# A change to a kernel

A Trainium2 kernel in Tile. Each change is traced through the code before it is run; then its result is given, and at the end why.

## The inputs

From the reference program:

~~~python
D_MODEL = 1024
BATCH = 1
SEQ = 256
DEPTH = 2
CHUNK = 64
N_MIXERS = 3
ALPHA = (2.0 * DEPTH) ** 0.25
BETA = (8.0 * DEPTH) ** -0.25
LN_EPS = 1e-5
RMS_EPS = 1e-6
SC_WIDTH = 3
MLA_HEADS = 8
QK_NOPE = 128
QK_ROPE = 64
V_HEAD = 128
Q_LORA = 3 * D_MODEL // 8
KV_LORA = D_MODEL // 4
ROPE_THETA = 10000.0
Q_BLOCK = 128
CONF_WIDTH = 31
D_FF = 4 * D_MODEL
N_A = len(range(0, DEPTH, N_MIXERS))
N_B = len(range(1, DEPTH, N_MIXERS))
N_C = len(range(2, DEPTH, N_MIXERS))
N_A_LAYERS = DEPTH // 2
N_B_LAYERS = DEPTH - N_A_LAYERS
EPS = 1e-6
D_RNN = D_MODEL
RG_HEADS = 4
RG_BLOCK = D_RNN // RG_HEADS
CONV_W = 4
RG_C = 8.0
HEAD_DIM = 128
N_HEADS = D_MODEL // HEAD_DIM
D_ATT = N_HEADS * HEAD_DIM
MOBA_BLOCK = 256
MOBA_TOPK = 3
Q_CHUNK = 16
NEG_INF = -1e30
_drawn_inputs = setup_inputs
def setup_inputs(seed=0):
    out = dict(first_inputs(seed))
    for name, value in second_inputs(seed + 1).items():
        if name != "x":
            out[name + "_2"] = value
    return out
def setup_inputs(seed=0):
    import zlib
    import numpy as np
    out = dict(_drawn_inputs(seed))
    spreads = {}
    factors = {'mla_g_q': 8.0,
     'mla_g_kv': 8.0,
     'mla_w_uk': 2.856,
     'norm_g_2': 8.0,
     'rg_conv_b_2': 7.553,
     'rg_b_a_2': 8.0,
     'rg_b_x_2': 8.0,
     'kv_norm_g_2': 8.0,
     'kv_mod_b_2': 8.0,
     'final_norm_g_2': 2.82}
    for name, (base, spread) in spreads.items():
        noise = np.random.default_rng([zlib.crc32(name.encode()), seed]).standard_normal(out[name].shape)
        drawn = base * np.exp(spread * noise) if base else spread * noise
        out[name] = jnp.asarray(drawn.astype(out[name].dtype))
    for name, factor in factors.items():
        out[name] = (out[name] * factor).astype(out[name].dtype)
    return out
~~~

## The kernel

This version passes the check below.

~~~python
import math
from contextlib import ExitStack
import concourse.bass as bass
import concourse.tile as tile
from concourse import mybir
from concourse.masks import make_identity
F32 = mybir.dt.float32
F32R = mybir.dt.float32r
BF16 = mybir.dt.bfloat16
AF = mybir.ActivationFunctionType
ALU = mybir.AluOpType
AX = mybir.AxisListType
PSUM = bass.MemoryType.PSUM
DRAM = bass.MemoryType.DRAM
P = 128
D = 1024
SEQ = 256
NF = 16
ALPHA = 4.0 ** 0.25
LN_EPS = 1e-5
RMS_EPS = 1e-6
MLA_SCALE = 192.0 ** -0.5
ATT_SCALE = 128.0 ** -0.5
RAW = 3
RING = 4
R_MIX, R_FF, R_NORM, R_KVN, R_FIN, R_MLA, R_MODB = 0, 4, 8, 10, 11, 12, 13
V_SH0, V_SC0, V_G0, V_KSH, V_KSC, V_SH1, V_SC1, V_G1 = range(8)
MOD_NORM = {V_SC0: R_NORM, V_KSC: R_KVN, V_SC1: R_NORM + 1}
def block_kernel(ctx, tc, d, out):
    nc = tc.nc
    PE, ACT, DVE, POOL = nc.tensor, nc.scalar, nc.vector, nc.gpsimd
    per = ctx.enter_context(tc.tile_pool(name="per", bufs=1))
    ring = ctx.enter_context(tc.tile_pool(name="ring", bufs=RING))
    psa = ctx.enter_context(tc.tile_pool(name="psa", bufs=4, space=PSUM))
    psm = ctx.enter_context(tc.tile_pool(name="psm", bufs=4, space=PSUM))
    drp = ctx.enter_context(tc.tile_pool(name="drp", bufs=1, space=DRAM))
    def bank(shape):
        return psm.tile(shape, F32, name="mm", tag="mm")
    entries = []
    index = {}
    def add(name, ap):
        index[name] = len([e for e in entries if e[0] == "w"])
        entries.append(("w", ap, name))
    def add_mod(v, q):
        entries.append(("m", d["mods"][v, q], (v, q)))
    mods = [(v, q) for v in range(8) for q in range(4)]
    def add_ff(layer):
        mine = mods[16 * layer:16 * layer + 16]
        for j in range(NF):
            add(f"f1_{layer}_{j}", d["ffa"][layer, j])
            if j >= 2:
                add(f"f2_{layer}_{j - 2}", d["ffb"][layer, j - 2])
                add_mod(*mine.pop(0))
                if j in (5, 9):
                    add_mod(*mine.pop(0))
        add(f"f2_{layer}_{NF - 2}", d["ffb"][layer, NF - 2])
        add(f"f2_{layer}_{NF - 1}", d["ffb"][layer, NF - 1])
    for p in range(4):
        for i, s in enumerate("chb"):
            if s == "b" and p in (1, 2):
                add(f"so{p - 1}", d["sc_out"][p - 1])
            add(f"s{s}{p}", d["sc_in"][3 * p + i])
    add("so2", d["sc_out"][2])
    add("so3", d["sc_out"][3])
    add_ff(0)
    add("mC", d["mla_c"])
    add("mA0", d["mla_a"][0])
    add("mA1", d["mla_a"][1])
    add("mP0", d["mla_p"][0])
    add("mQ", d["mla_q"])
    for p in range(1, 4):
        add(f"mP{p}", d["mla_p"][p])
        if p >= 2:
            add(f"mO{p - 2}", d["mla_o"][p - 2])
    add("mO2", d["mla_o"][2])
    add("mO3", d["mla_o"][3])
    add_ff(1)
    add("ru0", d["rg_in"][0])
    add("rg0", d["rg_in"][4])
    for h in range(1, 4):
        add(f"ru{h}", d["rg_in"][h])
        add(f"rx{h - 1}", d["rg_gate"][h - 1])
        if h >= 2:
            add(f"ro{h - 2}", d["rg_out"][h - 2])
        add(f"rg{h}", d["rg_in"][4 + h])
    add("rx3", d["rg_gate"][3])
    add("ro2", d["rg_out"][2])
    add("ro3", d["rg_out"][3])
    for p in range(4):
        for s, src, o in (("v", "w_kv", 4), ("k", "w_kv", 0), ("q", "att_in", 0), ("g", "att_in", 4)):
            add(f"a{s}{p}", d[src][o + p])
        if p:
            add(f"ao{p - 1}", d["att_out"][p - 1])
    add("ao3", d["att_out"][3])
    st = dict(dma=0, prep=0, wprep=0, freed=0)
    raws, ready = {}, {}
    freed_names = set()
    order = [e[2] for e in entries if e[0] == "w"]
    pend = []
    accs = {}
    def issue_dma(parts=1):
        i = st["dma"]
        if i >= len(entries):
            return
        st["dma"] += 1
        ap = entries[i][1]
        w = ap.shape[1]
        t = ring.tile([P, 2048], F32, name="raw", tag="raw", bufs=RAW)
        for k in range(parts):
            s = slice(k * w // parts, (k + 1) * w // parts)
            nc.sync.dma_start(t[:, s], ap[:, s])
        raws[i] = t
    def pieces(w):
        if w <= 1024:
            return [(0, w)]
        return [(0, w // 2), (w // 2, w)]
    def split(hi, lo, src):
        ACT.activation(hi, src, AF.Copy)
        DVE.tensor_tensor(lo, src, hi.bitcast(F32), ALU.subtract)
    def process():
        i = st["prep"]
        kind, ap, info = entries[i]
        w = ap.shape[1]
        if kind == "w":
            n = st["wprep"]
            if n >= RING and order[n - RING] not in freed_names:
                return None
            hi = ring.tile([P, 2048], F32R, name="whi", tag="whi")
            lo = ring.tile([P, 2048], F32R, name="wlo", tag="wlo")
            t = raws.pop(i)
            ps = pieces(w) if n > 0 else [(k * w // 4, (k + 1) * w // 4) for k in range(4)]
            for a, b in ps:
                split(hi[:, a:b], lo[:, a:b], t[:, a:b])
            ready[info] = (hi, lo)
            st["wprep"] += 1
        else:
            mod_part(raws.pop(i), *info)
        st["prep"] += 1
        issue_dma()
        return kind
    def pump(n=1):
        while n > 0 and st["prep"] < len(entries):
            k = process()
            if k is None:
                return
            if k == "w":
                n -= 1
        flush_mods()
    def get(name):
        while name not in ready:
            if process() is None:
                raise RuntimeError(f"{name} is used before a slot of the ring is free: {list(ready)}")
        return ready[name]
    def use(name, kt):
        hi, lo = get(name)
        w = entries_w[name]
        return (hi[:, :w].rearrange("p (k c) -> p k c", k=kt), lo[:, :w].rearrange("p (k c) -> p k c", k=kt))
    entries_w = {e[2]: e[1].shape[1] for e in entries if e[0] == "w"}
    def free(*names):
        for n in names:
            ready.pop(n)
            freed_names.add(n)
    x = [per.tile([P, D], F32, name=f"x{t}") for t in range(2)]
    a0 = [per.tile([P, 8, SEQ], F32R, name=f"a0{s}") for s in "hl"]
    cols = per.tile([P, 8, 12], F32, name="cols")
    ident = per.tile([P, P], F32, name="ident")
    identb = per.tile([P, P], BF16, name="identb")
    masks = per.tile([P, 2, P], BF16, name="masks")
    ones = per.tile([P, P], F32R, name="ones")
    cs = per.tile([P, 8], F32, name="cs")
    sp4 = per.tile([P, 8], F32, name="sp4")
    mhalf = per.tile([P, 1], F32, name="mhalf")
    POOL.memset(mhalf, -0.5)
    scratch = drp.tile([8, D], F32, name="scratch")
    def small(n=1):
        return per.tile([P, n], F32, name=f"small{n}", tag=f"small{n}", bufs=12)
    rowt = {}
    def load_row(key, src):
        t = per.tile([P, D], F32, name="row", tag="row", bufs=5)
        POOL.dma_start(t, src.partition_broadcast(P))
        rowt[key] = t
    def const_row(r):
        load_row(("c", r), d["rows"][r])
    def mod_row(v):
        load_row(("v", v), scratch[v])
    def mm_ws(ps, W, mov, nk):
        for n in range(2):
            c = slice(n * P, n * P + P)
            for k in range(nk):
                wh, wl = W[0][:, k, c], W[1][:, k, c]
                PE.matmul(ps[:, n, :], wh, mov[0][:, k, :], start=k == 0, stop=False)
                PE.matmul(ps[:, n, :], wh, mov[1][:, k, :], start=False, stop=False)
                PE.matmul(ps[:, n, :], wl, mov[0][:, k, :], start=False, stop=k == nk - 1)
    def mm_as(ps, W, sta, t, nk, k0=0, start=True, stop=True):
        s = slice(t * P, t * P + P)
        for k in range(nk):
            f, e = start and k == 0, stop and k == nk - 1
            ah, al = sta[0][:, k0 + k, s], sta[1][:, k0 + k, s]
            PE.matmul(ps, ah, W[0][:, k, :], start=f, stop=False)
            PE.matmul(ps, ah, W[1][:, k, :], start=False, stop=False)
            PE.matmul(ps, al, W[0][:, k, :], start=False, stop=e)
    def new_acc():
        return [[psa.tile([P, 512], F32, name="acc", tag="acc") for n in range(2)] for t in range(2)]
    def mm_out(acc, t, name, src, first, last):
        W = use(name, 2)
        s = slice(t * P, t * P + P)
        for k in range(2):
            f, e = first and k == 0, last and k == 1
            ah, al = src[0][:, k, s], src[1][:, k, s]
            for n in range(2):
                c = slice(n * 512, n * 512 + 512)
                PE.matmul(acc[t][n], ah, W[0][:, k, c], start=f, stop=False)
                PE.matmul(acc[t][n], ah, W[1][:, k, c], start=False, stop=False)
            for n in range(2):
                c = slice(n * 512, n * 512 + 512)
                PE.matmul(acc[t][n], al, W[0][:, k, c], start=False, stop=e)
    def transposed(src, dst, t, n):
        ps = bank([P, 4, P])
        for i in range(4):
            PE.transpose(ps[:, i, :], src[:, i * P:(i + 1) * P], ident)
        s = slice(t * P, t * P + P)
        split(dst[0][:, 4 * n:4 * n + 4, s], dst[1][:, 4 * n:4 * n + 4, s], ps)
    def ln_a(t, acc, g, b):
        sta = per.tile([P, 2, 6], F32, name="bnst", tag="bnst", bufs=2)
        mv, rs = small(2), small()
        for n in range(2):
            s = slice(n * 512, n * 512 + 512)
            DVE.scalar_tensor_tensor(x[t][:, s], x[t][:, s], ALPHA, acc[t][n], ALU.mult, ALU.add)
            DVE.bn_stats(sta[:, n, :], x[t][:, s])
        DVE.bn_aggr(mv, sta)
        POOL.tensor_scalar(rs, mv[:, 1:2], LN_EPS, None, ALU.add)
        POOL.tensor_tensor(rs, rs, mhalf, ALU.pow)
        for n in range(2):
            s = slice(n * 512, n * 512 + 512)
            DVE.scalar_tensor_tensor(x[t][:, s], x[t][:, s], mv[:, 0:1], g[:, s], ALU.subtract, ALU.mult)
        for n in range(2):
            s = slice(n * 512, n * 512 + 512)
            DVE.scalar_tensor_tensor(x[t][:, s], x[t][:, s], rs, b[:, s], ALU.mult, ALU.add)
    def ln_b(t, dst):
        for n in range(2):
            transposed(x[t][:, n * 512:n * 512 + 512], dst, t, n)
    def rstd_of(ss, n):
        ms, rs = small(), small()
        DVE.tensor_scalar(ms, ss[:, 0:1], 1.0 / n, RMS_EPS, ALU.mult, ALU.add)
        if ss.shape[1] == 2:
            DVE.scalar_tensor_tensor(ms, ss[:, 1:2], 1.0 / n, ms, ALU.mult, ALU.add)
        POOL.tensor_tensor(rs, ms, mhalf, ALU.pow)
        return rs
    def rms_x(t, wf):
        ss = small(2)
        for n in range(2):
            junk = wf()
            ACT.activation(junk, x[t][:, n * 512:n * 512 + 512], AF.Square, accum_out=ss[:, n:n + 1])
        return rstd_of(ss, D)
    def modulated(t, rs, G, B, wf):
        hs = []
        for n in range(2):
            s = slice(n * 512, n * 512 + 512)
            h = wf()
            DVE.scalar_tensor_tensor(h, x[t][:, s], rs, G[:, s], ALU.mult, ALU.mult)
            DVE.tensor_tensor(h, h, B[:, s], ALU.add)
            hs.append(h)
        return hs
    def mod_part(raw, v, q):
        if q == 0:
            accs[v] = ff_env["acc"]()
        acc = accs[v]
        for i in range(2):
            k = 2 * q + i
            w = raw[:, i * D:(i + 1) * D]
            if k == 0:
                DVE.tensor_scalar(acc, w, cs[:, 0:1], None, ALU.mult)
            else:
                DVE.scalar_tensor_tensor(acc, w, cs[:, k:k + 1], acc, ALU.mult, ALU.add)
        if q == 3:
            pend.append([0, v, None])
    ff_env = {}
    def flush_mods():
        for e in list(pend):
            age, v, hl = e
            env = ff_env
            if age == 0:
                acc = accs.pop(v)
                e[2] = []
                for n in range(2):
                    hi, lo = env["mh"](), env["ml"]()
                    split(hi, lo, acc[:, n * 512:n * 512 + 512])
                    bt = env["wf"]()
                    nc.sync.dma_start(bt[0:1, :], d["rows"][R_MODB + v:R_MODB + v + 1, n * 512:n * 512 + 512])
                    gt = None
                    if v in MOD_NORM:
                        gt = env["wf"]()
                        r = MOD_NORM[v]
                        nc.sync.dma_start(gt[0:1, :], d["rows"][r:r + 1, n * 512:n * 512 + 512])
                    e[2].append((hi, lo, bt, gt))
            elif age == 2:
                for n in range(2):
                    hi, lo, bt, gt = hl[n]
                    ps = bank([P, 512])
                    PE.matmul(ps, ones, hi, start=True, stop=False)
                    PE.matmul(ps, ones, lo, start=False, stop=True)
                    DVE.tensor_tensor(bt[0:1, :], bt[0:1, :], ps[0:1, :], ALU.add)
                    if gt is not None:
                        DVE.scalar_tensor_tensor(bt[0:1, :], bt[0:1, :], 1.0, gt[0:1, :], ALU.add, ALU.mult)
                    nc.sync.dma_start(scratch[v:v + 1, n * 512:n * 512 + 512], bt[0:1, :])
                pend.remove(e)
            e[0] += 1
    nc.scalar.dma_start(cols, d["cols"])
    with tc.tile_pool(name="start", bufs=1) as sp:
        xT = sp.tile([P, 8, SEQ], F32, name="xT")
        i0 = entries[0][1]
        t0 = ring.tile([P, 2048], F32, name="raw", tag="raw", bufs=RAW)
        for k in range(4):
            nc.scalar.dma_start(xT[:, 2 * k:2 * k + 2, :], d["xT"][:, 2 * k:2 * k + 2, :])
            nc.sync.dma_start(t0[:, 512 * k:512 * k + 512], i0[:, 512 * k:512 * k + 512])
        raws[0] = t0
        st["dma"] = 1
        for _ in range(RAW - 1):
            issue_dma()
        make_identity(nc, ident)
        whi = ring.tile([P, 2048], F32R, name="whi", tag="whi")
        wlo = ring.tile([P, 2048], F32R, name="wlo", tag="wlo")
        for k in range(4):
            s = slice(2 * k, 2 * k + 2)
            split(a0[0][:, s, :], a0[1][:, s, :], xT[:, s, :])
            c = slice(512 * k, 512 * k + 512)
            split(whi[:, c], wlo[:, c], t0[:, c])
    ready[order[0]] = (whi, wlo)
    raws.pop(0)
    st["prep"] = 1
    st["wprep"] = 1
    issue_dma()
    pump(RING - 1)
    for t in range(2):
        nc.scalar.dma_start(x[t], d["x"][t])
    DVE.tensor_copy(identb, ident)
    of = per.tile([P, P], F32, name="of")
    POOL.memset(of, 1.0)
    DVE.tensor_copy(ones, of)
    maskf = per.tile([P, 2, P], F32, name="maskf")
    nc.scalar.dma_start(maskf, d["masks"])
    DVE.tensor_copy(masks, maskf)
    for r in range(4):
        const_row(R_MIX + r if r < 2 else R_FF + r - 2)
    tiny = ctx.enter_context(tc.tile_pool(name="tiny", bufs=1))
    ACT.activation(cs, cols[:, :, 11], AF.Sigmoid)
    DVE.tensor_tensor(cs, cs, cols[:, :, 11], ALU.mult)
    lam = cols[:, :, 10]
    e_, z_, q_, s_, m_ = (tiny.tile([P, 8], F32, name=f"tiny{i}") for i in range(5))
    DVE.scalar_tensor_tensor(z_, lam, -1.0, lam, ALU.mult, ALU.min)
    POOL.memset(e_, math.e)
    POOL.tensor_tensor(e_, e_, z_, ALU.pow)
    DVE.tensor_scalar(z_, e_, 2.0, None, ALU.add)
    DVE.reciprocal(z_, z_)
    DVE.tensor_tensor(z_, z_, e_, ALU.mult)
    DVE.tensor_tensor(q_, z_, z_, ALU.mult)
    DVE.memset(s_, 1.0 / 19)
    for n in range(17, 0, -2):
        DVE.tensor_tensor(s_, s_, q_, ALU.mult)
        DVE.tensor_scalar(s_, s_, 1.0 / n, None, ALU.add)
    DVE.tensor_tensor(s_, s_, z_, ALU.mult)
    DVE.tensor_scalar(m_, lam, -1.0, 0.0, ALU.mult, ALU.max)
    DVE.scalar_tensor_tensor(sp4, s_, 2.0, m_, ALU.mult, ALU.add)
    DVE.tensor_scalar(sp4, sp4, 4.0, None, ALU.mult)
    def phase(es, nwf, **tags):
        pool = es.enter_context(tc.tile_pool(name="ph", bufs=1))
        def wf(shape=(P, 512)):
            return pool.tile(list(shape), F32, name="wf", tag="wf", bufs=nwf)
        def mk(tag, bufs):
            def f():
                return pool.tile([P, 512], F32R, name=tag, tag=tag, bufs=bufs)
            return f
        return pool, wf, {k: mk(k, b) for k, b in tags.items()}
    def hl(f):
        return [f["oh"](), f["ol"]()]
    def v3(t):
        return t.rearrange("p (a b) -> p a b", a=2)
    def pair(f, h, l):
        return [v3(f[h]()), v3(f[l]())]
    def finish(acc, names, srcs, first, after0):
        for i in range(2):
            mm_out(acc, 0, names[i], srcs[i], first and i == 0, i == 1)
        after0()
        for i in range(2):
            mm_out(acc, 1, names[i], srcs[i], first and i == 0, i == 1)
        free(*names)
    def hybrid_t(names, movs, t, wf):
        ps = bank([P, 512])
        for i, nm in enumerate(names):
            mm_as(ps[:, 256 * i:256 * i + 256], use(nm, 8), movs[i], t, 8)
        s = wf()
        ACT.activation(s, ps, AF.Copy)
        return s
    def hybrid_T(ss):
        out_ = []
        for i in range(2):
            ps = bank([P, 2, SEQ])
            for t in range(2):
                for n in range(2):
                    PE.transpose(ps[:, n, t * P:(t + 1) * P], ss[t][:, 256 * i + n * P:256 * i + n * P + P], ident)
            out_.append(ps)
        return out_
    def feed_forward(layer, acc_prev, env, ln_rows, start_ln):
        wf, f = env["wf"], env["f"]
        def relu2(ps):
            r, h = wf(), wf()
            hh = pair(f, "oh", "ol")
            ACT.activation(r, ps.rearrange("p a b -> p (a b)"), AF.Relu)
            DVE.tensor_tensor(h, r, r, ALU.mult)
            ACT.activation(hh[0].rearrange("p a b -> p (a b)"), r, AF.Square)
            DVE.tensor_tensor(hh[1].rearrange("p a b -> p (a b)"), h,
                              hh[0].rearrange("p a b -> p (a b)").bitcast(F32), ALU.subtract)
            return hh
        nm = [f"f1_{layer}_0", f"f1_{layer}_1"]
        start_ln(0)
        s0 = hybrid_t(nm, [a0, a0], 0, wf)
        start_ln(1)
        s1 = hybrid_t(nm, [a0, a0], 1, wf)
        free(*nm)
        pump(2)
        hid = {}
        acc = None
        for j in range(2, NF):
            ps = bank([P, 2, SEQ])
            mm_ws(ps, use(f"f1_{layer}_{j}", 8), a0, 8)
            free(f"f1_{layer}_{j}")
            if j == 2:
                pT = hybrid_T([s0, s1])
                hid[0] = relu2(pT[0])
                hid[1] = relu2(pT[1])
            hid[j] = relu2(ps)
            pump()
            if acc is None:
                acc = new_acc()
            nm2 = f"f2_{layer}_{j - 2}"
            for t in range(2):
                mm_out(acc, t, nm2, hid[j - 2], j == 2, False)
            del hid[j - 2]
            free(nm2)
            pump()
        return acc, [f"f2_{layer}_{NF - 2}", f"f2_{layer}_{NF - 1}"], [hid[NF - 2], hid[NF - 1]]
    def scores(qT, kT, mask, pe=None):
        banks = []
        for hh in range(2):
            ps = bank([P, 2, SEQ])
            for t in range(2):
                s = slice(t * P, t * P + P)
                o = ps[:, t, :]
                ql, qh = qT[1][:, hh, s], qT[0][:, hh, s]
                PE.matmul(o, qh, kT[0][:, hh, :], start=True, stop=False)
                PE.matmul(o, qh, kT[1][:, hh, :], start=False, stop=False)
                PE.matmul(o, ql, kT[0][:, hh, :], start=False, stop=False)
                if pe is not None:
                    qp, kp, pr = pe
                    r = slice(hh * 64, hh * 64 + 64)
                    PE.matmul(o, qp[0][r, pr, s], kp[0][r, :], start=False, stop=False)
                    PE.matmul(o, qp[0][r, pr, s], kp[1][r, :], start=False, stop=False)
                    PE.matmul(o, qp[1][r, pr, s], kp[0][r, :], start=False, stop=False)
                PE.matmul(o[:, s], identb, mask, start=False, stop=True)
            banks.append(ps)
        return banks
    def softmax(banks, scale, wf):
        res = []
        for hh in range(2):
            mx, nm, sm, rc = small(2), small(2), small(2), small(2)
            ps = banks[hh]
            for t in range(2):
                DVE.reduce_max(mx[:, t:t + 1], ps[:, t, :P * (t + 1)], axis=AX.X)
            DVE.tensor_scalar(nm, mx, -scale, None, ALU.mult)
            p = wf()
            for t in range(2):
                ACT.activation(p[:, P * t:P * t + P * (t + 1)], ps[:, t, :P * (t + 1)], AF.Exp,
                               bias=nm[:, t:t + 1], scale=scale, accum_out=sm[:, t:t + 1])
            res.append((p, sm, rc))
        for p, sm, rc in res:
            DVE.reciprocal(rc, sm)
            for t in range(2):
                s = slice(P * t, P * t + P * (t + 1))
                DVE.tensor_scalar(p[:, s], p[:, s], rc[:, t:t + 1], None, ALU.mult)
        return [r[0] for r in res]
    def attend(ps_, pts, vt):
        for hh in range(2):
            p = ps_[hh]
            pb = bank([P, 3, P])
            for i, c in enumerate((256, 0, 128)):
                PE.transpose(pb[:, i, :], p[:, c:c + P], ident)
            split(pts[hh][0][:, 1:4, :], pts[hh][1][:, 1:4, :], pb)
        o = bank([P, 2, SEQ])
        for hh in range(2):
            c = slice(hh * P, hh * P + P)
            for k in range(2):
                m = slice(2 - 2 * k, 4 - 2 * k)
                vh, vl = vt[0][:, k, c], vt[1][:, k, c]
                PE.matmul(o[:, hh, :], vh, pts[hh][0][:, m, :], start=k == 0, stop=False)
                PE.matmul(o[:, hh, :], vh, pts[hh][1][:, m, :], start=False, stop=False)
                PE.matmul(o[:, hh, :], vl, pts[hh][0][:, m, :], start=False, stop=k == 1)
        return o
    def prob_tiles(pool):
        pts = []
        for hh in range(2):
            pr = [pool.tile([P, 4, P], F32R, name=f"pt{hh}{s}") for s in "hl"]
            for t in pr:
                DVE.tensor_copy(t[:, 0, :], zero)
            pts.append(pr)
        return pts
    zero = per.tile([P, P], F32, name="zero")
    POOL.memset(zero, 0.0)
    es = ExitStack()
    pool, wf, f = phase(es, 10, oh=3, ol=3, mh=2, ml=2)
    ff_env.update(wf=wf, f=f, mh=f["mh"], ml=f["ml"],
                  acc=lambda: pool.tile([P, D], F32, name="macc", tag="macc", bufs=2))
    chp = [pool.tile([P, 2, SEQ + 2], F32, name=f"chp{i}") for i in range(2)]
    for t in chp:
        POOL.memset(t, 0.0)
    gs = {}
    acc = new_acc()
    for p in range(4):
        pc = bank([P, 2, SEQ])
        mm_ws(pc, use(f"sc{p}", 8), a0, 8)
        free(f"sc{p}")
        c_sb = wf()
        ACT.activation(c_sb, pc.rearrange("p a b -> p (a b)"), AF.Copy)
        pump()
        ph = bank([P, 2, SEQ])
        mm_ws(ph, use(f"sh{p}", 8), a0, 8)
        free(f"sh{p}")
        ch = chp[p % 2]
        DVE.tensor_tensor(ch[:, :, 2:], v3(c_sb), ph, ALU.mult)
        cv = v3(wf())
        for i in range(2):
            j = 2 * p + i
            DVE.tensor_scalar(cv[:, i, :], ch[:, i, 2:258], cols[:, j, 2:3], None, ALU.mult)
            DVE.scalar_tensor_tensor(cv[:, i, :], ch[:, i, 1:257], cols[:, j, 1:2], cv[:, i, :], ALU.mult, ALU.add)
            DVE.scalar_tensor_tensor(cv[:, i, :], ch[:, i, 0:256], cols[:, j, 0:1], cv[:, i, :], ALU.mult, ALU.add)
        pump()
        if p in (1, 2):
            for t in range(2):
                mm_out(acc, t, f"so{p - 1}", gs[p - 1], p == 1, False)
            free(f"so{p - 1}")
            pump()
        pb = bank([P, 2, SEQ])
        mm_ws(pb, use(f"sb{p}", 8), a0, 8)
        free(f"sb{p}")
        g = v3(wf())
        DVE.tensor_tensor(g, cv, pb, ALU.mult)
        gs[p] = pair(f, "oh", "ol")
        split(gs[p][0], gs[p][1], g)
        pump()
    def lnrows(base, i):
        return rowt[("c", base + 2 * i)], rowt[("c", base + 2 * i + 1)]
    def ln_start(acc, g, b):
        def run(t):
            if t == 0:
                ln_b(0, a0)
                ln_a(1, acc, g, b)
            else:
                ln_b(1, a0)
        return run
    g, b = lnrows(R_MIX, 0)
    finish(acc, ["so2", "so3"], [gs[2], gs[3]], False, lambda: ln_a(0, acc, g, b))
    acc2, names, srcs = feed_forward(0, acc, ff_env, None, ln_start(acc, g, b))
    const_row(R_MIX + 2)
    const_row(R_MIX + 3)
    g2, b2 = lnrows(R_FF, 0)
    finish(acc2, names, srcs, False, lambda: ln_a(0, acc2, g2, b2))
    while pend:
        flush_mods()
    ln_b(0, a0)
    pump(1)
    ln_a(1, acc2, g2, b2)
    es.close()
    es = ExitStack()
    pool, wf, f = phase(es, 8, qh=1, ql=1, kh=1, kl=1, vh=2, vl=2, oh=2, ol=2)
    a1 = [pool.tile([P, 8, SEQ], F32R, name=f"a1{s}") for s in "hl"]
    rope = pool.tile([P, 2, 2, 64], F32, name="rope")
    nc.sync.dma_start(rope, d["rope"])
    gq = pool.tile([P, 640], F32, name="gq")
    POOL.dma_start(gq, d["rows"][R_MLA, 0:640].partition_broadcast(P))
    pts = prob_tiles(pool)
    def down_c(t):
        pc = bank([P, 256])
        mm_as(pc, use("mC", 8), a0, t, 8)
        return pc
    def down_a(t):
        pa = bank([P, 448])
        mm_as(pa, use("mA0", 4), a0, t, 4, 0, True, False)
        mm_as(pa, use("mA1", 4), a0, t, 4, 4, False, True)
        return pa
    def norm_c(t, pc):
        ss, n = small(), wf()
        ACT.activation(n[:, :256], pc, AF.Square, accum_out=ss)
        rs = rstd_of(ss, 256)
        DVE.scalar_tensor_tensor(n[:, :256], pc, rs, gq[:, 384:640], ALU.mult, ALU.mult)
        return n
    def norm_a(t, pa):
        ss, n, m = small(), wf(), wf()
        ACT.activation(n[:, :384], pa[:, :384], AF.Square, accum_out=ss)
        rs = rstd_of(ss, 384)
        kp = pa[:, 384:448]
        C, S = rope[:, t, 0, :], rope[:, t, 1, :]
        DVE.tensor_tensor(m[:, 0:64], kp, C, ALU.mult)
        DVE.tensor_tensor(m[:, 64:96], kp[:, 32:64], S[:, 0:32], ALU.mult)
        DVE.tensor_tensor(m[:, 96:128], kp[:, 0:32], S[:, 32:64], ALU.mult)
        for i in range(2):
            DVE.tensor_tensor(n[:, 384 + 64 * i:448 + 64 * i], m[:, 0:64], m[:, 64:128], ALU.add)
        DVE.scalar_tensor_tensor(n[:, :384], pa[:, :384], rs, gq[:, :384], ALU.mult, ALU.mult)
        return n
    def put(n, t, k0, cnt):
        ps = bank([P, cnt, P])
        for i in range(cnt):
            PE.transpose(ps[:, i, :], n[:, i * P:(i + 1) * P], ident)
        s = slice(t * P, t * P + P)
        split(a1[0][:, k0:k0 + cnt, s], a1[1][:, k0:k0 + cnt, s], ps)
    pc0 = down_c(0)
    pa0 = down_a(0)
    ln_b(1, a0)
    nc0 = norm_c(0, pc0)
    na0 = norm_a(0, pa0)
    pc1 = down_c(1)
    free("mC")
    pump()
    nc1 = norm_c(1, pc1)
    pa1 = down_a(1)
    free("mA0", "mA1")
    put(nc0, 0, 4, 2)
    put(nc1, 1, 4, 2)
    put(na0, 0, 0, 4)
    na1 = norm_a(1, pa1)
    pump(2)
    cq = [a[:, 0:3, :] for a in a1]
    kp = [a[:, 3, :] for a in a1]
    ckv = [a[:, 4:6, :] for a in a1]
    qpe = [a[:, 0:4, :] for a in a0]
    def part(name, lo, hi, kt):
        return [w[:, lo:hi].rearrange("p (k c) -> p k c", k=kt) for w in get(name)]
    def up_kv(p):
        pk = bank([P, 2, SEQ])
        mm_ws(pk, part(f"mP{p}", 768, 1280, 2), ckv, 2)
        kT = pair(f, "kh", "kl")
        split(kT[0], kT[1], pk)
        pv = bank([P, 2, 256])
        for t in range(2):
            mm_as(pv[:, t, :], part(f"mP{p}", 1280, 1792, 2), ckv, t, 2)
        vt = pair(f, "vh", "vl")
        split(vt[0], vt[1], pv)
        return kT, vt
    def up_q(p):
        pq = bank([P, 2, SEQ])
        mm_ws(pq, part(f"mP{p}", 0, 768, 3), cq, 3)
        qT = pair(f, "qh", "ql")
        split(qT[0], qT[1], pq)
        return qT
    def q_pe(t):
        pq = bank([P, 8, 64])
        mm_as(pq.rearrange("p a b -> p (a b)"), use("mQ", 3), cq, t, 3)
        A, B = wf(), wf()
        A3, B3 = (y.rearrange("p (h c) -> p h c", h=8) for y in (A, B))
        C = rope[:, t, 0, :][:, None, :].to_broadcast([P, 8, 64])
        S = rope[:, t, 1, :][:, None, :].to_broadcast([P, 8, 64])
        DVE.tensor_tensor(A3, pq, C, ALU.mult)
        DVE.tensor_tensor(B3[:, :, 0:32], pq[:, :, 32:64], S[:, :, 0:32], ALU.mult)
        DVE.tensor_tensor(B3[:, :, 32:64], pq[:, :, 0:32], S[:, :, 32:64], ALU.mult)
        DVE.tensor_tensor(A, A, B, ALU.add)
        return A
    kT, vt = up_kv(0)
    A0 = q_pe(0)
    put(na1, 1, 0, 4)
    A1 = q_pe(1)
    free("mQ")
    qT = up_q(0)
    free("mP0")
    transposed(A0, qpe, 0, 0)
    transposed(A1, qpe, 1, 0)
    pump(2)
    os_ = {}
    acc = None
    for p in range(4):
        sb = scores(qT, kT, masks[:, 0, :], (qpe, kp, p))
        pr = softmax(sb, MLA_SCALE, wf)
        v_p = vt
        if p < 3:
            qT = up_q(p + 1)
            kT, vt = up_kv(p + 1)
            free(f"mP{p + 1}")
            pump()
        if p in (1, 3):
            if acc is None:
                acc = new_acc()
            q = 0 if p == 1 else 1
            for t in range(2):
                mm_out(acc, t, f"mO{q}", os_[q], q == 0, False)
            free(f"mO{q}")
            pump()
        o = attend(pr, pts, v_p)
        os_[p] = pair(f, "oh", "ol")
        split(os_[p][0], os_[p][1], o)
    const_row(R_FF + 2)
    const_row(R_FF + 3)
    g3, b3 = lnrows(R_MIX, 1)
    finish(acc, ["mO2", "mO3"], [os_[2], os_[3]], False, lambda: ln_a(0, acc, g3, b3))
    es.close()
    es = ExitStack()
    pool, wf, f = phase(es, 10, oh=3, ol=3, mh=2, ml=2)
    ff_env.update(wf=wf, f=f, mh=f["mh"], ml=f["ml"],
                  acc=lambda: pool.tile([P, D], F32, name="macc", tag="macc", bufs=2))
    acc4, names, srcs = feed_forward(1, acc, ff_env, None, ln_start(acc, g3, b3))
    mod_row(V_SC0)
    mod_row(V_SH0)
    g4, b4 = lnrows(R_FF, 1)
    finish(acc4, names, srcs, False, lambda: ln_a(0, acc4, g4, b4))
    while pend:
        flush_mods()
    G, B = rowt[("v", V_SC0)], rowt[("v", V_SH0)]
    def h_of(t, wf):
        rs = rms_x(t, wf)
        return modulated(t, rs, G, B, wf)
    hs0 = h_of(0, wf)
    for n in range(2):
        transposed(hs0[n], a0, 0, n)
    ln_a(1, acc4, g4, b4)
    s0 = hybrid_t(["ru0", "rg0"], [a0, a0], 0, wf)
    hs1 = h_of(1, wf)
    for n in range(2):
        transposed(hs1[n], a0, 1, n)
    s1 = hybrid_t(["ru0", "rg0"], [a0, a0], 1, wf)
    pT = hybrid_T([s0, s1])
    free("ru0", "rg0")
    es.close()
    es = ExitStack()
    pool, wf, f = phase(es, 14, oh=3, ol=3, uh=2, ul=2)
    upad = [pool.tile([P, 2, SEQ + 4], F32, name=f"upad{i}") for i in range(2)]
    for t in upad:
        POOL.memset(t[:, :, 0:3], 0.0)
    mod_row(V_G0)
    mod_row(V_KSC)
    mod_row(V_KSH)
    mod_row(V_SC1)
    ucs, sgs, ys = {}, {}, {}
    def conv_u(h, pu):
        up = upad[h % 2]
        ACT.activation(up[:, :, 3:259], pu, AF.Copy)
        uc = v3(wf())
        for i in range(2):
            j = 2 * h + i
            DVE.tensor_scalar(uc[:, i, :], up[:, i, 3:259], cols[:, j, 6:7], cols[:, j, 7:8], ALU.mult, ALU.add)
            for k in range(3):
                DVE.scalar_tensor_tensor(uc[:, i, :], up[:, i, 2 - k:258 - k], cols[:, j, 5 - k:6 - k], uc[:, i, :],
                                         ALU.mult, ALU.add)
        uT = pair(f, "uh", "ul")
        split(uT[0], uT[1], uc)
        ucs[h] = (uc, uT)
    def gate_g(h, pg):
        sg = v3(wf())
        ACT.activation(sg, pg, AF.Sigmoid)
        DVE.tensor_tensor(sg, sg, pg, ALU.mult)
        sgs[h] = sg
    def recur(h):
        uc, uT = ucs.pop(h)
        ra, gi = v3(wf()), v3(wf())
        for gate, dst, b in ((0, ra, 8), (1, gi, 9)):
            ps = bank([P, 2, SEQ])
            mm_ws(ps, part(f"rx{h}", 512 * gate, 512 * gate + 512, 2), uT, 2)
            for i in range(2):
                ACT.activation(dst[:, i, :], ps[:, i, :], AF.Sigmoid, bias=cols[:, 2 * h + i, b:b + 1])
        free(f"rx{h}")
        for i in range(2):
            ACT.activation(ra[:, i, :], ra[:, i, :], AF.Tanh, scale=sp4[:, 2 * h + i:2 * h + i + 1])
        DVE.tensor_tensor(gi, gi, uc, ALU.mult)
        sq, w = v3(wf()), v3(wf())
        ACT.activation(sq, ra, AF.Sqrt)
        DVE.tensor_scalar(w, ra, 1.0, None, ALU.add)
        DVE.reciprocal(w, w)
        DVE.tensor_scalar(ra, w, 2.0, -1.0, ALU.mult, ALU.add)
        DVE.tensor_tensor(w, w, gi, ALU.mult)
        DVE.scalar_tensor_tensor(w, sq, 2.0, w, ALU.mult, ALU.mult)
        for i in range(2):
            DVE.tensor_tensor_scan(sq[:, i, :], ra[:, i, :], w[:, i, :], 0.0, ALU.mult, ALU.add)
        sg = sgs.pop(h)
        DVE.tensor_tensor(sq, sq, sg, ALU.mult)
        ys[h] = pair(f, "oh", "ol")
        split(ys[h][0], ys[h][1], sq)
    conv_u(0, pT[0])
    gate_g(0, pT[1])
    pump(2)
    acc = new_acc()
    for h in range(1, 4):
        pu = bank([P, 2, SEQ])
        mm_ws(pu, use(f"ru{h}", 8), a0, 8)
        free(f"ru{h}")
        recur(h - 1)
        conv_u(h, pu)
        pump(2)
        if h >= 2:
            for t in range(2):
                mm_out(acc, t, f"ro{h - 2}", ys[h - 2], h == 2, False)
            free(f"ro{h - 2}")
            pump()
        pg = bank([P, 2, SEQ])
        mm_ws(pg, use(f"rg{h}", 8), a0, 8)
        free(f"rg{h}")
        gate_g(h, pg)
        pump()
    recur(3)
    pump()
    gate = rowt[("v", V_G0)]
    def residual(t, acc, gate, wf):
        for n in range(2):
            s = slice(n * 512, n * 512 + 512)
            y = wf()
            DVE.tensor_tensor(y, acc[t][n], gate[:, s], ALU.mult)
            DVE.tensor_tensor(x[t][:, s], x[t][:, s], y, ALU.add)
    finish(acc, ["ro2", "ro3"], [ys[2], ys[3]], False, lambda: residual(0, acc, gate, wf))
    es.close()
    es = ExitStack()
    pool, wf, f = phase(es, 10, qh=1, ql=1, kh=1, kl=1, vh=2, vl=2, oh=2, ol=2)
    a1 = [pool.tile([P, 8, SEQ], F32R, name=f"a1{s}") for s in "hl"]
    pts = prob_tiles(pool)
    mod_row(V_SH1)
    Gk, Bk = rowt[("v", V_KSC)], rowt[("v", V_KSH)]
    G1, B1 = rowt[("v", V_SC1)], rowt[("v", V_SH1)]
    pv = bank([P, 2, 256])
    nk = []
    for t in range(2):
        if t == 1:
            residual(1, acc, gate, wf)
        rs = rms_x(t, wf)
        hk = modulated(t, rs, Gk, Bk, wf)
        for n in range(2):
            transposed(hk[n], a0, t, n)
        mm_as(pv[:, t, :], use("av0", 8), a0, t, 8)
        ps = bank([P, 512])
        mm_as(ps[:, 0:256], use("ak0", 8), a0, t, 8)
        h1 = modulated(t, rs, G1, B1, wf)
        for n in range(2):
            transposed(h1[n], a1, t, n)
        mm_as(ps[:, 256:512], use("aq0", 8), a1, t, 8)
        s = wf()
        ACT.activation(s, ps, AF.Copy)
        nk.append(s)
    vt = pair(f, "vh", "vl")
    split(vt[0], vt[1], pv)
    free("av0", "ak0", "aq0")
    pk, pq = hybrid_T(nk)
    kT = pair(f, "kh", "kl")
    split(kT[0], kT[1], pk)
    qT = pair(f, "qh", "ql")
    split(qT[0], qT[1], pq)
    mod_row(V_G1)
    const_row(R_FIN)
    pump(3)
    acc = new_acc()
    os_ = {}
    for p in range(4):
        if p:
            pv = bank([P, 2, 256])
            pk, pq = bank([P, 2, SEQ]), bank([P, 2, SEQ])
            mm_ws(pk, use(f"ak{p}", 8), a0, 8)
            kT = pair(f, "kh", "kl")
            split(kT[0], kT[1], pk)
            mm_ws(pq, use(f"aq{p}", 8), a1, 8)
            qT = pair(f, "qh", "ql")
            split(qT[0], qT[1], pq)
            for t in range(2):
                mm_as(pv[:, t, :], use(f"av{p}", 8), a0, t, 8)
            free(f"av{p}", f"ak{p}", f"aq{p}")
            vt = pair(f, "vh", "vl")
            split(vt[0], vt[1], pv)
        sb = scores(qT, kT, masks[:, 1, :])
        pr = softmax(sb, ATT_SCALE, wf)
        pg = bank([P, 2, SEQ])
        mm_ws(pg, use(f"ag{p}", 8), a1, 8)
        free(f"ag{p}")
        sg = v3(wf())
        ACT.activation(sg, pg, AF.Sigmoid)
        DVE.tensor_tensor(sg, sg, pg, ALU.mult)
        pump(2)
        if p in (1, 2):
            for t in range(2):
                mm_out(acc, t, f"ao{p - 1}", os_[p - 1], p == 1, False)
            free(f"ao{p - 1}")
            pump()
        o = attend(pr, pts, vt)
        of_ = v3(wf())
        DVE.tensor_tensor(of_, sg, o, ALU.mult)
        os_[p] = pair(f, "oh", "ol")
        split(os_[p][0], os_[p][1], of_)
        pump(2)
    gate1, fin = rowt[("v", V_G1)], rowt[("c", R_FIN)]
    def last(t):
        residual(t, acc, gate1, wf)
        rs = rms_x(t, wf)
        for n in range(2):
            s = slice(n * 512, n * 512 + 512)
            y = wf()
            DVE.scalar_tensor_tensor(y, x[t][:, s], rs, fin[:, s], ALU.mult, ALU.mult)
            nc.sync.dma_start(out[0, t * P:(t + 1) * P, s], y)
    finish(acc, ["ao2", "ao3"], [os_[2], os_[3]], False, lambda: last(0))
    last(1)
    es.close()
def kernel(**inputs):
    import numpy as _np
    import concourse.bacc as _bacc
    from concourse.bass_utils import run_bass_kernel_spmd as _run
    A = {k: _np.asarray(v) for k, v in inputs.items()}
    f32 = _np.float32
    def ws(w):
        k, n = w.shape
        return w.reshape(k // P, P, n // 256, 256).transpose(2, 1, 0, 3).reshape(n // 256, P, -1)
    def os(w):
        k, n = w.shape
        return w.reshape(k // 256, 2, P, n).transpose(0, 2, 1, 3).reshape(k // 256, P, -1)
    def kt(w):
        k, n = w.shape
        return w.reshape(k // P, P, n).transpose(1, 0, 2).reshape(P, -1)
    def col(v):
        return v.reshape(8, P).T
    x = A["x"][0]
    sci = ws(A["sc_w_in"][0])
    w_uq = A["mla_w_uq"][0].reshape(384, 8, 192)
    nope = w_uq[:, :, :128].reshape(384, 1024)
    pe = w_uq[:, :, 128:].reshape(384, 512)
    dkv = A["mla_w_dkv"][0]
    down = _np.concatenate([A["mla_w_dq"][0], dkv[:, 256:]], axis=1)
    wuk, wuv = A["mla_w_uk"][0].reshape(256, 1024), A["mla_w_uv"][0].reshape(256, 1024)
    mod_w, mod_b, kvw, kvb = A["mod_w_2"], A["mod_b_2"], A["kv_mod_w_2"], A["kv_mod_b_2"]
    s = [slice(i * D, (i + 1) * D) for i in range(3)]
    vec_w = [mod_w[0][:, s[0]], mod_w[0][:, s[1]], mod_w[0][:, s[2]], kvw[:, s[0]], kvw[:, s[1]],
             mod_w[1][:, s[0]], mod_w[1][:, s[1]], mod_w[1][:, s[2]]]
    vec_b = [mod_b[0][s[0]], mod_b[0][s[1]], mod_b[0][s[2]], kvb[s[0]], kvb[s[1]],
             mod_b[1][s[0]], mod_b[1][s[1]], mod_b[1][s[2]]]
    mla_row = _np.concatenate([A["mla_g_q"][0], A["mla_g_kv"][0], _np.zeros(D - 640, f32)])
    rows = []
    for g, b in (("ln_mix_g", "ln_mix_b"), ("ln_ff_g", "ln_ff_b")):
        for i in range(2):
            rows += [A[g][i], A[b][i]]
    rows += [A["norm_g_2"][0], A["norm_g_2"][1], A["kv_norm_g_2"], A["final_norm_g_2"], mla_row] + vec_b
    cols = [col(A["sc_conv_w"][0][k]) for k in range(3)]
    cols += [col(A["rg_conv_w_2"][0][k]) for k in range(4)]
    cols += [col(A[n][0]) for n in ("rg_conv_b_2", "rg_b_a_2", "rg_b_x_2", "rg_lambda_2")]
    cols += [col(A["c_2"][0])]
    wa, wx = A["rg_w_a_2"][0], A["rg_w_x_2"][0]
    pos = _np.arange(SEQ, dtype=f32)
    inv = f32(10000.0) ** (-_np.arange(0, 64, 2, dtype=f32) / f32(64))
    ang = pos[:, None] * inv[None, :]
    c_, s_ = _np.cos(ang), _np.sin(ang)
    rope = _np.stack([_np.concatenate([c_, c_], 1), _np.concatenate([-s_, s_], 1)], 1).astype(f32)
    rope = rope.reshape(2, P, 2, 64).transpose(1, 0, 2, 3)
    i = _np.arange(P)
    chunk = _np.where(i[None, :] // 64 > i[:, None] // 64, -1e30, 0.0)
    tri = _np.where(i[None, :] > i[:, None], -1e30, 0.0)
    masks = _np.stack([chunk, tri], 1).astype(f32)
    data = {
        "x": x.reshape(2, P, D),
        "xT": x.T.reshape(8, P, SEQ).transpose(1, 0, 2),
        "sc_in": _np.stack([sci[o + p] for p in range(4) for o in (4, 8, 0)]),
        "sc_out": os(A["sc_w_out"][0]),
        "ffa": _np.stack([ws(w) for w in A["ff_w1"]]),
        "ffb": _np.stack([os(w) for w in A["ff_w2"]]),
        "mla_c": kt(dkv[:, :256]),
        "mla_a": _np.stack([kt(down[:512]), kt(down[512:])]),
        "mla_q": kt(pe),
        "mla_p": _np.stack([_np.concatenate([kt(w[:, 256 * p:256 * p + 256]) for w in (nope, wuk, wuv)], 1)
                            for p in range(4)]),
        "mla_o": os(A["mla_w_o"][0]),
        "rg_in": ws(A["rg_w_in_2"][0]),
        "rg_gate": _np.stack([_np.concatenate([kt(wa[h]), kt(wx[h])], 1) for h in range(4)]),
        "rg_out": os(A["rg_w_out_2"][0]),
        "w_kv": ws(A["w_kv_2"]),
        "att_in": ws(A["att_w_in_2"][0]),
        "att_out": os(A["att_w_out_2"][0]),
        "mods": _np.stack([os(w) for w in vec_w]),
        "rows": _np.stack(rows),
        "cols": _np.stack(cols, 2),
        "rope": rope,
        "masks": masks,
    }
    nc = _bacc.Bacc("TRN2", target_bir_lowering=False, num_devices=1)
    arrays, d = {}, {}
    for name, a in data.items():
        a = _np.ascontiguousarray(a)
        arrays[f"in_{name}_dram"] = a
        d[name] = nc.dram_tensor(f"in_{name}_dram", a.shape, mybir.dt.from_np(a.dtype), kind="ExternalInput").ap()
    out = nc.dram_tensor("out_0_dram", (1, SEQ, D), F32, kind="ExternalOutput").ap()
    with tile.TileContext(nc) as tc, ExitStack() as ctx, tc.manual_schedule():
        block_kernel(ctx, tc, d, out)
    r = _run(nc, [arrays], core_ids=[0])
    return r.results[0]["out_0_dram"]
~~~

## The check

Each version is built for the chip and then run in the instruction-level simulator with its race detector on. The run must end, and the outputs must be finite and agree with the reference within bounds. A version can fail by a data race, a semaphore race, a deadlock, NaN or inf, wrong values, a read of memory that it has not written, or a refusal by the build. The simulator fills memory that was never written with NaN and refuses most reads of bytes that still belong to an earlier tile. Tile gives a tile its slot at its first write; tiles of one tag take their slots in the order in which the code first writes them, while other ready work may be reordered; a deadlock over slots is found when the kernel is built.

## Change 1, to the kernel above

~~~diff
--- before.py
+++ after.py
@@ -125,8 +125,8 @@
             n = st["wprep"]
             if n >= RING and order[n - RING] not in freed_names:
                 return None
-            hi = ring.tile([P, 2048], F32R, name="whi", tag="whi")
-            lo = ring.tile([P, 2048], F32R, name="wlo", tag="wlo")
+            hi = ring.tile([P, 2048], F32R, name=f"wh_{info}", tag="whi")
+            lo = ring.tile([P, 2048], F32R, name=f"wl_{info}", tag="wlo")
             t = raws.pop(i)
             ps = pieces(w) if n > 0 else [(k * w // 4, (k + 1) * w // 4) for k in range(4)]
             for a, b in ps:
@@ -138,7 +138,7 @@
         st["prep"] += 1
         issue_dma()
         return kind
-    def pump(n=1):
+    def pump(n=99):
         while n > 0 and st["prep"] < len(entries):
             k = process()
             if k is None:
@@ -318,8 +318,8 @@
         for _ in range(RAW - 1):
             issue_dma()
         make_identity(nc, ident)
-        whi = ring.tile([P, 2048], F32R, name="whi", tag="whi")
-        wlo = ring.tile([P, 2048], F32R, name="wlo", tag="wlo")
+        whi = ring.tile([P, 2048], F32R, name="wh_first", tag="whi")
+        wlo = ring.tile([P, 2048], F32R, name="wl_first", tag="wlo")
         for k in range(4):
             s = slice(2 * k, 2 * k + 2)
             split(a0[0][:, s, :], a0[1][:, s, :], xT[:, s, :])
~~~

### Trace

1. The hunks in order:
   - `process` renames the tiles of tags `whi`/`wlo`. Shapes and tags stay.
   - `pump` gets the default `n=99` in place of 1. This touches the tags `raw`, `whi`, `wlo`, `macc`, `mh`, `ml`, the list `pend`, and when `flush_mods` runs.
   - The first weight pair is renamed `wh_first`/`wl_first`, with the same tags.

2. Names. Could a rename give a tile its own slots? The tags `whi`/`wlo` are still written out and `ring` has `bufs=RING`, so four slots remain shared. `ready[info]` and `ready[order[0]]` hold tile objects, so no lookup goes by tile name. Bytes are unchanged.

3. Eager weights. Could `process` claim a ring slot whose reader is not yet in the code? The guard `if n >= RING and order[n - RING] not in freed_names: return None` still stands, and `free` runs after the last `use`. `get` needs only that guard to hold when it is called, and running ahead cannot make it fail. The weight ring is sound.

4. How `pump` now ends. With n=99, and weights still left in `entries`, the loop leaves through `if k is None: return`. That return comes before `flush_mods()`. So a default pump no longer flushes anything until the entries run out. Only explicit counts, such as `pump(2)`, can reach the flush.

5. First trips in feed-forward 0. The order is so2, so3, f1_0, f1_1, f1_2, f2_0, mod, f1_3, f2_1, mod, f1_4, f2_2, mod. After `free(*nm)`, `pump(2)` takes f1_2 and f2_0 and flushes an empty `pend`. At j=2, the pump after `free(f1_0_2)` takes a mod, f1_3, f2_1, a mod and f1_4. It then stops at f2_2, because f2_0 is held. It returns with no flush. The second pump, once f2_0 is freed, goes on to the next held slot and returns the same way. Every pump in the j loop is a default one.

6. Middle trips. The mods of layer 0 are v=0..3 with four parts each. The entry list places parts 1, 2, 3 at j=2, 3, 4, two at j=5 (4, 5), then 6, 7, 8, two at j=9 (9, 10), 11, 12, and part 13 at j=12. Part 9 is v=2, q=0, and part 13 is v=3, q=0. Each q=0 takes a new `macc`, `bufs=2`. At v=2, q=0 the slot of v=0 is wanted. Its last readers are the `split(hi, lo, acc[...])` calls of `flush_mods`. Those now come only in `while pend: flush_mods()`, after `finish(acc2, ...)`.

7. Could reordering of ready work rescue this? In code order, the DVE write of v=2 stands before the splits that release v=0: a cycle. Suppose instead that the later splits may be hoisted.
   - The splits of v=0 fill both `mh` and both `ml` slots, which releases one `macc`, so v=2 can start.
   - v=3 needs the `macc` of v=1, whose splits need `mh` slots from v=0.
   - Those slots are released by `PE.matmul(ps, ones, hi, ...)` at age 2, into a `mm` bank.
   - `mm` tiles are first written in code order, so that bank comes after the banks of f1_0_13, f1_0_14 and f1_0_15.

8. Do those banks depend on v=3? The part v=3, q=0 holds one of the `RAW = 3` raw slots. After it come f1_13, f2_11, v=3 q=1, f1_14 and so on. The next raws fill the other two slots, v=3 q=1 needs a raw and the same accumulator, and f1_14 and f1_15 lie behind it. Raw tiles are first written in code order, so the weights of j=14 and 15 never all load. Their banks are never written and the late flush matmul cannot run. The cycle closes even under free reordering.

9. The flush loop itself also asks more than its slots: in its first round all four `pend` entries have age 0. That is 8 `mh` tiles on 2 slots, with every reader two rounds later. In code order this is a second cycle: the fifth flush matmul needs an `mm` bank, and the DVE adds that release the four banks stand behind the subtractions of the last splits, which wait for `mh` slots.

10. Does Python stop earlier? `accs[v]` is popped only at age 0 and `ff_env` is set before any mod. The mods of layer 1 lie behind f1_1_2 and f2_1_0, and after the frees in `finish` no MLA pump remains to reach them. No exception arises, so tracing ends and the scheduler meets the slots.

11. Weighing: the renames are harmless. The skipped flush leaves `macc` waiting on a release that stands behind it, on every schedule. No access gets that far wrong in value or unordered. The forecast is a deadlock over slots, found when the kernel is built.

Verdict before the run: it deadlocks (chance of passing: 3 in 100).

### Result

The version deadlocked.

~~~text
DeadlockException: Deadlock detected!
Tile macc_1918 (needed by I-1919, InstTensorScalarPtr from kernel.py::272) is waiting for a slot of tag 'macc' (without tag= or offset=, a tile's tag is its name) of pool 'ph' (bufs=2); all of that tag's slots are held by macc_1339, macc_1513.
Tile raw_1921 (needed by I-1922, InstDMACopy from kernel.py::111) is waiting for a slot of tag 'raw' (without tag= or offset=, a tile's tag is its name) of pool 'ring' (bufs=3); all of that tag's slots are held by raw_1819, raw_1884, raw_1916.
If the tiles on a line above must be live at the same time, raise bufs= for their tag or give some of them another tag.
  line 984, in kernel: with tile.TileContext(nc) as tc, ExitStack() as ctx, tc.manual_schedule():
~~~

## Trying a fix

Steps 4 and 7 found it: `macc_1918` is the accumulator of v=2, and `macc_1339` and `macc_1513` are those of v=0 and v=1, unflushed. `raw_1921` waits behind it, as step 8 says. A pump stopped by the ring must still reach `flush_mods()`.

~~~diff
--- before.py
+++ after.py
@@ -143,5 +143,5 @@
             k = process()
             if k is None:
-                return
+                break
             if k == "w":
                 n -= 1
~~~

Each default pump now runs to the held slot and flushes once. Recounted, v=0 completes at j=3, v=1 at 6, v=2 at 9 and v=3 at 13, always in the second pump. Two flushes per j finish each vector before the next needs `mh`, and v=2 starts at j=7, after v=0 released its `macc`. The last vector drains at j=14. The added risk is flush timing on `wf` and `mm`; at most four `wf` tiles stay pending. Chance of passing: 91 in 100.

The patched version passed the check.

The run confirms the one-line patch for the check; the patched version was not run on a chip. It cures the fault and keeps `n=99` and the new tile names. It gives up no part of the change. One reference in the cause is off: "as step 8 says" points to a step about raws behind v=3, while the stop here is at v=2. No other place needs mending.

## Why change 1 failed

A slot is released only after the last use of its tile, so where the scheduler does not move those uses ahead, they have to stand before the write that wants the slot. The rule follows from the code and from the message, in which the build waits for such a slot. Before the change, `n=1` let most pumps end by count and fall through to `flush_mods()`, so the early return was seldom the way out.

On a chip. The build stops while the instructions are being ordered, so no program exists and nothing reaches a chip.

The trace in hindsight. Steps 4 to 6 decided it: the early return skips the flush, and part 9 wants a third `macc` on two slots. Recounted, the part positions (two at j=5 and j=9, part 13 at j=12) hold.

The result settles that scheduling did not rescue the first wait. The message names a `macc` and a `raw` tile, which fits a stop at v=2. Steps 7 and 8 suppose hoisted splits and a stop at v=3, a case that the run did not reach. Within that case step 8 goes too far in saying that the banks of j=14 and 15 are both never written: the splits of f1_13 and f2_11 release their raw slots, so f1_14 can still load and its bank can be written. Only f1_15 stays out, once q=0, 1 and 2 of v=3 hold all three raw slots, and that is enough for the cycle. Step 9 is also wrong that every reader of an `mh` tile comes two rounds later: the subtraction in `split` reads it at once, and it is the matmul at age 2 that keeps the slot. The cycle of step 9 follows from the code, though not from eight `mh` tiles on two slots alone: it also takes the four `mm` banks and the code order of the DVE work. It was not reached either. The patched version does not meet it, because the flushes inside the `j` loop take each vector through ages 0 to 2 before the next one is ready, and `pend` is empty before `while pend: flush_mods()`.

To carry over. When a change makes a prefetch loop run until it is refused, check what stands after its early return: work skipped there may be the only reader that releases a small tag, so count the tiles taken before the next place where that work runs.
